# A change to a kernel

A Trainium2 kernel in Tile. Each change is traced through the code before it is run; then its result is given, and at the end why.

## The inputs

From the reference program:

~~~python
D_MODEL = 1024
BATCH = 1
SEQ = 256
DEPTH = 2
CHUNK = 64
HEAD_DIM = 64
ROPE_THETA = 10000.0
EPS = 1e-6
D_FF = 2816
Q_BLOCK = 128
DSA_Q_BLOCK = 32
A_HEADS = D_MODEL // (4 * HEAD_DIM)
A_VDIM = 2 * HEAD_DIM
B_HEADS = D_MODEL // (2 * HEAD_DIM)
IDX_HEADS = 8
IDX_DIM = 32
TOPK_MAX = 256
C_HEADS = D_MODEL // HEAD_DIM
C_LEFT_CHUNKS = 8
MAX_REL = 256
REL_TABLE = MAX_REL + CHUNK
MIX_WIDTH = A_HEADS * A_VDIM + B_HEADS * HEAD_DIM
EVEN_SIZES = (2 * A_HEADS * HEAD_DIM, 2 * A_HEADS * HEAD_DIM, A_HEADS * A_VDIM,
              B_HEADS * HEAD_DIM, B_HEADS * HEAD_DIM, B_HEADS * HEAD_DIM,
              IDX_HEADS * IDX_DIM, IDX_DIM, IDX_HEADS)
EVEN_PROJ = sum(EVEN_SIZES)
EVEN_SPLITS = [sum(EVEN_SIZES[:i + 1]) for i in range(len(EVEN_SIZES) - 1)]
kernel_name = "hybrid_chunk_causal_diff_dsa_band"
_drawn_inputs = setup_inputs
def setup_inputs(seed: int = 0) -> dict:
    key = jax.random.key(seed)
    ks = jax.random.split(key, 12)
    n_even = (DEPTH + 1) // 2
    n_odd = DEPTH // 2
    nrm = jax.random.normal
    f32 = jnp.float32
    return {
        "x": nrm(ks[0], (BATCH, SEQ, D_MODEL), f32),
        "norm_g": 1.0 + 0.01 * nrm(ks[1], (DEPTH, 6, D_MODEL), f32),
        "ffn_wg": nrm(ks[2], (DEPTH, 2, D_MODEL, D_FF), f32) * D_MODEL ** -0.5,
        "ffn_wu": nrm(ks[3], (DEPTH, 2, D_MODEL, D_FF), f32) * D_MODEL ** -0.5,
        "ffn_wd": nrm(ks[4], (DEPTH, 2, D_FF, D_MODEL), f32) * D_FF ** -0.5,
        "even_w_in": nrm(ks[5], (n_even, D_MODEL, EVEN_PROJ), f32) * D_MODEL ** -0.5,
        "even_w_out": nrm(ks[6], (n_even, MIX_WIDTH, D_MODEL), f32) * MIX_WIDTH ** -0.5,
        "even_lambda": 0.1 * nrm(ks[7], (n_even, 4, HEAD_DIM), f32),
        "even_subln": 1.0 + 0.01 * nrm(ks[8], (n_even, A_VDIM), f32),
        "odd_w_in": nrm(ks[9], (n_odd, D_MODEL, 3 * D_MODEL), f32) * D_MODEL ** -0.5,
        "odd_w_out": nrm(ks[10], (n_odd, D_MODEL, D_MODEL), f32) * D_MODEL ** -0.5,
        "odd_rel_bias": 0.1 * nrm(ks[11], (n_odd, C_HEADS, REL_TABLE), f32),
    }
def setup_inputs(seed=0):
    import zlib
    import numpy as np
    out = dict(_drawn_inputs(seed))
    spreads = {}
    factors = {'even_subln': 6.567, 'odd_rel_bias': 3.161}
    for name, (base, spread) in spreads.items():
        noise = np.random.default_rng([zlib.crc32(name.encode()), seed]).standard_normal(out[name].shape)
        drawn = base * np.exp(spread * noise) if base else spread * noise
        out[name] = __import__('jax').numpy.asarray(drawn.astype(out[name].dtype))
    for name, factor in factors.items():
        out[name] = (out[name] * factor).astype(out[name].dtype)
    return out
~~~

## The kernel

This version passes the check below. Parts that the changes do not touch are left out, as marked.

~~~python
import heapq
from contextlib import ExitStack
import concourse.bass as bass
import concourse.tile as tile
from concourse import mybir
from concourse.masks import make_identity
from concourse._compat import with_exitstack
F32 = mybir.dt.float32
F32R = mybir.dt.float32r
AF = mybir.ActivationFunctionType
ALU = mybir.AluOpType
P = 128
S = 256
D = 1024
DFF = 2816
KT = D // P
EPS = 1e-6
NEG = -1.0e30
LAM0 = 0.8 - 0.6
CH = 256
NCH = DFF // CH
TOPK = 64
SLOTS = {"raw": 3, "w": 4, "xT": 2, "t2": 9, "blk": 10, "g": 2, "pt": 2, "ps": 4, "y": 4, "sm": 32}
LAT = {"PE": 0.2, "ACT": 0.07, "DVE": 0.1, "POOL": 0.14, "DMA": 2.0}
PERC = 2.6
LEAD = 9.0
ND = 4
class Ref:
    def __init__(self, make, tag=None, n=1):
        self.make, self.tag, self.n, self.t, self.left = make, tag, n, None, 0
class Plan:
    def __init__(self):
        self.ops, self.pos = [], 0.0
        self.wr, self.rd = {}, {}
    def op(self, eng, us, fn, w=(), r=(), pos=None, after=(), lat=None):
        o = {"eng": eng, "us": us, "fn": fn, "pos": self.pos if pos is None else pos, "out": [], "ready": 0.0,
             "lat": LAT[eng[0]] if lat is None else lat, "id": len(self.ops), "end": None}
        deps = {id(a): a for a in after}
        assert all(k in self.wr for k in r)
        for k in list(r) + list(w):
            if k in self.wr:
                deps[id(self.wr[k])] = self.wr[k]
        for k in w:
            for a in self.rd.get(k, ()):
                deps[id(a)] = a
        for k in w:
            self.wr[k], self.rd[k] = o, []
        for k in r:
            self.rd.setdefault(k, []).append(o)
        o["n"] = len(deps)
        for a in deps.values():
            a["out"].append(o)
        refs = {id(q): q for q in (k[0] if isinstance(k, tuple) else k for k in list(r) + list(w))}
        o["refs"] = [q for q in refs.values() if q.tag]
        for q in o["refs"]:
            q.left += 1
        self.ops.append(o)
        return o
    def main(self, us, fn, w=(), r=()):
        self.last = self.op(("PE",), us, fn, w, r)
        self.pos += us
        return self.last
    def issue(self):
        free = dict(SLOTS)
        eng = {e: 0.6 for e in LAT}
        heap = {e: [] for e in LAT}
        ev, n = [], 0
        todo = len(self.ops)
        def push(o):
            for e in o["eng"]:
                heapq.heappush(heap[e], (o["pos"], o["id"], o))
        def event(t, kind, x):
            nonlocal n
            n += 1
            heapq.heappush(ev, (t, n, kind, x))
# ... lines 76 to 79 left out
        now = 0.0
        while ev:
            now = ev[0][0]
            while ev and ev[0][0] <= now + 1e-9:
                _, _, kind, x = heapq.heappop(ev)
                if kind == "ready":
                    push(x)
                elif kind == "free":
                    free[x.tag] += x.n
            for e in heap:
                if eng[e] > now + 1e-9:
                    continue
                skip, got = [], None
                while heap[e]:
                    z = heapq.heappop(heap[e])
# ... lines 95 to 98 left out
                    fits = all(free[q.tag] >= sum(p.n for p in need if p.tag == q.tag) for q in need)
                    if fits and e != o["eng"][0] and eng[o["eng"][0]] < now + 0.5:
                        fits = False
                    if fits:
                        got = o
                        break
                    skip.append(z)
                for z in skip:
                    heapq.heappush(heap[e], z)
                if got is None:
                    continue
                o = got
                for q in need:
                    free[q.tag] -= q.n
                    q.t = q.make()
                us = o["us"][e] if isinstance(o["us"], dict) else o["us"]
                o["fn"](e) if isinstance(o["us"], dict) else o["fn"]()
                end = eng[e] = o["end"] = now + us
                todo -= 1
                event(end, "", None)
                for d in o["out"]:
                    d["n"] -= 1
                    d["ready"] = max(d["ready"], end + (0.0 if e in d["eng"] else o["lat"]))
                    if d["n"] == 0:
                        event(max(d["ready"], now), "ready", d)
                for q in o["refs"]:
                    q.left -= 1
                    if q.left == 0:
                        event(end + 0.05, "free", q)
        assert todo == 0, [(o["eng"], o["pos"], o["n"], [q.tag for q in o["refs"]])
                           for o in self.ops if o["end"] is None][:20]
        return now
def n_act(n, psum=False, ap=0):
    return (0.05 if psum else 0.09) + n * 0.000833 + 0.093 * ap
def n_dve(n, fast=False):
    return 0.07 + n * (0.00052 if fast else 0.00104)
@with_exitstack
# ... lines 136 to 153 left out
):
    nc = tc.nc
    ctx.enter_context(tc.manual_schedule())
    cp = ctx.enter_context(tc.tile_pool(name="const", bufs=1))
    wp = ctx.enter_context(tc.tile_pool(name="wts", bufs=SLOTS["w"]))
    ap_ = ctx.enter_context(tc.tile_pool(name="acts", bufs=1))
    sp = ctx.enter_context(tc.tile_pool(name="small", bufs=8))
    pp = ctx.enter_context(tc.tile_pool(name="ps", bufs=4, space=bass.MemoryType.PSUM))
    pl = Plan()
    op, main = pl.op, pl.main
    PE, ACT, DVE, POOL, DMA = ("PE",), ("ACT",), ("DVE",), ("POOL",), ("DMA",)
    uid = [0]
    def nm(s):
        uid[0] += 1
        return f"{s}_{uid[0]}"
    def bank(tag="ps"):
        return Ref(lambda: pp.tile([P, 512], F32, tag=tag, name=nm(tag), bufs=SLOTS[tag]), tag)
    def t2():
        return Ref(lambda: ap_.tile([P, 512], F32, tag="t2", name=nm("t2"), bufs=SLOTS["t2"]), "t2")
    def blk(dt=F32R):
        return Ref(lambda: ap_.tile([P, 1024], dt, tag="blk", name=nm("blk"), bufs=SLOTS["blk"]), "blk")
    def sm(w):
        return Ref(lambda: sp.tile([P, w], F32, tag="sm", name=nm("sm"), bufs=SLOTS["sm"], padded_shape=[P, 8]), "sm")
    def const(shape, name):
        q = Ref(None)
        q.t = cp.tile(shape, F32, name=name)
        return q
    class Unit:
        def __init__(self, src, a, b):
            self.src, self.a, self.b = src, a, b
            self.ref = None
            self.step = 512 if (a * b) % 512 == 0 else b
        def start(self):
            f, a, b = self.a * self.b, self.a, self.b
            pos = pl.pos - LEAD
            raw = Ref(lambda: wp.tile([P, 2048], F32, tag="raw", name=nm("raw"), bufs=SLOTS["raw"]), "raw")
            self.ref = Ref(lambda: tuple(wp.tile([P, 2048], F32R, tag="w" + c, name=nm("w" + c)) for c in "hl"), "w")
# ... lines 191 to 196 left out
            for p in range(0, f, self.step):
                sl = slice(p, p + self.step)
                half = 0 if p < f // 2 else 1
                def hi(sl=sl):
                    nc.scalar.copy(self.ref.t[0][:, sl], raw.t[:, sl])
                def lo(e, sl=sl):
                    (nc.vector if e == "DVE" else nc.gpsimd).tensor_sub(
                        self.ref.t[1][:, sl], raw.t[:, sl], self.ref.t[0][:, sl].bitcast(F32))
                i = p // self.step
                op(ACT, n_act(self.step), hi, r=[(raw, half)], w=[(self.ref, i, 0)], pos=pos + i * 0.1)
                op(("DVE", "POOL"), {"DVE": n_dve(self.step), "POOL": 0.11 + self.step * 0.00218}, lo,
                   r=[(raw, half), (self.ref, i, 0)], w=[(self.ref, i, 1)], pos=pos + i * 0.1 + 0.05)
        def part(self, k, c0, c1):
            if self.ref is None:
                self.start()
            i0, i1 = (k * self.b + c0) // self.step, (k * self.b + c1 - 1) // self.step
            keys = [(self.ref, i, j) for i in range(i0, i1 + 1) for j in range(2)]
            return keys, lambda: tuple(z[:, k * self.b + c0:k * self.b + c1] for z in self.ref.t)
    def kp(w2d, c0, c1):
        return w2d[:, c0:c1].rearrange("(k p) c -> p k c", p=P)
    X = [const([P, D], f"X{t}") for t in range(2)]
    HS = (slice(0, 512), slice(512, 1024))
    def load_x(t, h, pos):
        op(DMA, 0.73, lambda: nc.sync.dma_start(X[t].t[:, HS[h]], x[t * P:(t + 1) * P, HS[h]]), w=[(X[t], h)], pos=pos)
    def load_g(l, i, pos, after=()):
        g = Ref(lambda: ap_.tile([P, D], F32, tag="g", name=nm("g"), bufs=SLOTS["g"]), "g")
        src = norm_g[l, i:i + 1, :].partition_broadcast(P)
        if (l, i) == (0, 0):
            op(DMA, 1.45, lambda: nc.sync.dma_start(g.t, src), w=[g], pos=pos)
        else:
            op(POOL, 0.1, lambda: nc.gpsimd.dma_start(g.t, src), w=[g], pos=pos, lat=6.0, after=after)
        return g
    for h in range(2):
        load_x(0, h, -100)
    g00 = load_g(0, 0, -99)
    for h in range(2):
        load_x(1, h, -LEAD - 8 + 2.7)
    nhalf = const([P, 4], "nhalf")
    warm = const([P, 1], "warm")
    ident = const([P, P], "ident")
    op(DVE, 0.05, lambda: nc.vector.memset(nhalf.t, -0.5), w=[nhalf], pos=-100)
    op(ACT, 1.5, lambda: nc.scalar.activation(warm.t, nhalf.t[:, 0:1], AF.Silu), r=[nhalf], w=[warm], pos=-100)
    op(POOL, 0.6, lambda: make_identity(nc, ident.t), w=[ident], pos=-100)
    cmask = const([P, 384], "cmask")
    r64 = const([P, 2, 2, 64], "r64")
    r32 = const([P, 2, 2, 32], "r32")
    subc = const([P, 1], "subc")
    sub8 = const([P, 1], "sub8")
    lt = const([P, 256], "lt")
    selm = const([P, 384], "selm")
    def mask():
        nc.gpsimd.memset(cmask.t, 0.0)
        nc.gpsimd.memset(cmask.t[0:64, 64:128], NEG)
        nc.gpsimd.memset(cmask.t[0:64, 128 + 192:384], NEG)
    def more_consts(after):
        for dst, src in ((r64, rope64), (r32, rope32), (subc, e_sub.rearrange("a d -> d a")),
                         (lt, e_lam.rearrange("a b -> (a b)").unsqueeze(0).partition_broadcast(P))):
            op(POOL, 0.1, lambda d=dst, s=src: nc.gpsimd.dma_start(d.t, s), w=[dst], lat=6.0, after=after)
        op(POOL, 0.7, mask, w=[cmask], after=after)
        op(POOL, 0.2, lambda: nc.gpsimd.tensor_scalar(sub8.t, subc.t, 1.0 - LAM0, None, op0=ALU.mult), r=[subc], w=[sub8])
    def split(dst, wk, src, rk, n, scale=None, sk=(), psum=True, pos=None):
        def hi():
            h = dst()[0]
            if scale is None:
                nc.scalar.copy(h, src())
            else:
                nc.scalar.activation(h, src(), AF.Copy, scale=scale() if callable(scale) else scale)
        def lo():
            h, l = dst()
            if scale is None:
                nc.vector.tensor_sub(l, src(), h.bitcast(F32))
            else:
                nc.vector.scalar_tensor_tensor(l, src(), scale() if callable(scale) else scale, h.bitcast(F32),
                                               op0=ALU.mult, op1=ALU.subtract)
        op(ACT, n_act(n, psum, int(callable(scale))), hi, r=list(rk) + list(sk), w=wk[0], pos=pos)
        op(DVE, n_dve(n), lo, r=list(rk) + list(sk) + wk[0], w=wk[1], pos=pos)
    def mm3(o, a, b, start, stop):
        (ah, al), (bh, bl) = a, b
        nc.tensor.matmul(o, ah, bh, start=start, stop=False)
        nc.tensor.matmul(o, ah, bl, start=False, stop=False)
        nc.tensor.matmul(o, al, bh, start=False, stop=stop)
    def transposes(src, rk, nblk, pos=None):
        b = bank()
        def f():
            s = src()
            for k in range(nblk):
                nc.tensor.transpose(b.t[:, k * P:(k + 1) * P], s[:, k * P:(k + 1) * P], ident.t)
        op(PE, 0.111 * nblk, f, r=list(rk) + [ident], w=[b], pos=pos)
        return b
    def new_xT():
        return Ref(lambda: tuple(ap_.tile([P, KT, S], F32R, tag="xT" + c, name=nm("xT" + c), bufs=SLOTS["xT"])
                                 for c in "hl"), "xT")
    def xk(xT, t, h):
        return [(xT, t, h, 0), (xT, t, h, 1)]
    def rstd(s, ep, pos):
        def v():
            nc.vector.tensor_scalar(s.t[:, 2:3], s.t[:, 0:1], s.t[:, 1:2], ep, op0=ALU.add, op1=ALU.add)
        op(DVE, 0.13, v, r=[(s, 0), (s, 1)], w=[(s, 2)], pos=pos)
        def p():
            nc.gpsimd.tensor_tensor(s.t[:, 3:4], s.t[:, 2:3], nhalf.t[:, 0:1], op=ALU.pow)
        op(POOL, 0.46, p, r=[(s, 2), nhalf], w=[(s, 3)], pos=pos)
    def prenorm(t, xT, g):
        pos = pl.pos
        s = sm(4)
        xn = []
        for h in range(2):
            q = t2()
            def sq(h=h, q=q):
                nc.scalar.activation(q.t, X[t].t[:, HS[h]], AF.Square, scale=1.0 / 32, accum_out=s.t[:, h:h + 1])
            op(ACT, n_act(512, ap=1), sq, r=[(X[t], h)], w=[(s, h), q], pos=pos)
            z = t2()
            xn.append(z)
            def mg(h=h, z=z):
                nc.vector.tensor_mul(z.t, X[t].t[:, HS[h]], g.t[:, HS[h]])
            op(DVE, n_dve(512), mg, r=[(X[t], h), g], w=[z], pos=pos + 0.02)
        rstd(s, EPS, pos)
        for h in range(2):
            def sc(h=h):
                nc.vector.tensor_scalar(xn[h].t, xn[h].t, s.t[:, 3:4], None, op0=ALU.mult)
            op(DVE, n_dve(512, True) + 0.06, sc, r=[(s, 3)], w=[xn[h]], pos=pos)
        for h in range(2):
            b = transposes(lambda h=h: xn[h].t, [xn[h]], 4, pos)
            k = xk(xT, t, h)
            split(lambda h=h: tuple(z[:, h * 4:h * 4 + 4, t * P:(t + 1) * P] for z in xT.t), ([k[0]], [k[1]]),
                  lambda b=b: b.t.rearrange("p (k c) -> p k c", c=P), [b], 512, pos=pos)
    def postnorm(t, y, g, half):
        pos = pl.pos - 1.3
        s = sm(4)
        sc = (1.0 / 16) if half else (1.0 / 32)
        yg = []
        for h in range(2):
            q = t2()
            def sq(h=h, q=q):
                nc.scalar.activation(q.t, y[h].t, AF.Square, scale=sc, accum_out=s.t[:, h:h + 1])
            op(ACT, n_act(512, True, 1), sq, r=[y[h]], w=[(s, h), q], pos=pos)
            z = t2()
            yg.append(z)
            def mg(h=h, z=z):
                nc.vector.tensor_mul(z.t, y[h].t, g.t[:, HS[h]])
            op(DVE, n_dve(512), mg, r=[y[h], g], w=[z], pos=pos + 0.01)
        rstd(s, 4 * EPS if half else EPS, pos)
        for h in range(2):
            def up(h=h):
                nc.vector.scalar_tensor_tensor(X[t].t[:, HS[h]], yg[h].t, s.t[:, 3:4], X[t].t[:, HS[h]],
                                               op0=ALU.mult, op1=ALU.add)
            op(DVE, n_dve(512) + 0.06, up, r=[yg[h], (s, 3)], w=[(X[t], h)], pos=pos)
    def down(t, unit, lhs, lk, y, kt0, first, last):
        for n in range(2):
            for k in range(2):
                wk, w = unit.part(k, n * 512, (n + 1) * 512)
                def f(n=n, k=k, w=w):
                    mm3(y[t][n].t, tuple(z[:, kt0 + k, t * P:(t + 1) * P] for z in lhs()), w(),
                        first and k == 0, last and k == 1)
                main(0.648, f, r=wk + lk, w=[y[t][n]])
    def new_y():
        return [[bank("y") for _ in range(2)] for _ in range(2)]
    def ffn(l, j, xT, nxt):
        U = [[Unit(kp(w[l, j], c * CH, (c + 1) * CH), KT, CH) for w in (wg, wu)] for c in range(NCH)]
        Dn = [Unit(kp(wd[l, j, c * CH:(c + 1) * CH, :], 0, D), 2, D) for c in range(NCH)]
        hT = [blk() for _ in range(NCH)]
        def hv(c):
            return tuple(hT[c].t[:, i * 512:(i + 1) * 512].rearrange("p (k c) -> p k c", c=S) for i in range(2))
        def hk(c, t):
            return [(hT[c], t, 0), (hT[c], t, 1)]
        def tok(c, t):
            b, s = bank(), t2()
            for i in range(2):
                for k in range(KT):
                    wk, w = U[c][i].part(k, 0, CH)
                    def f(i=i, k=k, w=w):
                        mm3(b.t[:, i * CH:(i + 1) * CH], tuple(z[:, k, t * P:(t + 1) * P] for z in xT.t), w(),
                            k == 0, k == KT - 1)
                    main(0.327, f, r=wk + xk(xT, t, k // 4), w=[(b, i)])
            op(ACT, n_act(CH, True), lambda: nc.scalar.activation(s.t[:, :CH], b.t[:, :CH], AF.Silu),
               r=[(b, 0), (b, 1)], w=[s])
            op(DVE, n_dve(CH), lambda: nc.vector.tensor_mul(s.t[:, :CH], s.t[:, :CH], b.t[:, CH:]), r=[(b, 1)], w=[s])
            b2 = transposes(lambda: s.t, [s], 2)
            k = hk(c, t)
            split(lambda: tuple(z[:, :, t * P:(t + 1) * P] for z in hv(c)), ([k[0]], [k[1]]),
                  lambda: b2.t[:, :S].rearrange("p (k c) -> p k c", c=P), [b2], S)
        def gate_up(c):
            s = t2()
            for i in range(2):
                b = bank()
                for m in range(2):
                    for k in range(KT):
                        wk, w = U[c][i].part(k, m * P, (m + 1) * P)
                        def f(b=b, m=m, k=k, w=w):
                            mm3(b.t[:, m * S:(m + 1) * S], w(), tuple(z[:, k, :] for z in xT.t), k == 0, k == KT - 1)
                        main(0.327, f, r=wk + xk(xT, 0, k // 4) + xk(xT, 1, k // 4), w=[b])
                if i == 0:
                    op(ACT, n_act(512, True), lambda b=b: nc.scalar.activation(s.t, b.t, AF.Silu), r=[b], w=[s])
                else:
                    op(DVE, n_dve(512), lambda b=b: nc.vector.tensor_mul(s.t, s.t, b.t), r=[b], w=[s])
            k = hk(c, 0), hk(c, 1)
            split(lambda: hv(c), ([k[0][0], k[1][0]], [k[0][1], k[1][1]]),
                  lambda: s.t.rearrange("p (k c) -> p k c", c=S), [s], 512, psum=False)
        for t in range(2):
            for c in range(2):
                tok(c, t)
        y = new_y()
        for c in range(2, NCH):
            gate_up(c)
            if c < NCH - ND + 2:
                for t in range(2):
                    down(t, Dn[c - 2], lambda c=c: hv(c - 2), hk(c - 2, t), y, 0, c == 2, False)
        for t in range(2):
            for c in range(NCH - ND, NCH):
                down(t, Dn[c], lambda c=c: hv(c), hk(c, t), y, 0, False, c == NCH - 1)
            nxt(t, y[t])
    KL = (P, S)
    C0 = (0, P)
    QS = tuple(slice(C0[t], C0[t] + KL[t]) for t in range(2))
    def pair(w2d, c0, c1):
        return [Unit(kp(w2d[kh * 512:(kh + 1) * 512, :], c0, c1), 4, c1 - c0) for kh in range(2)]
    def proj_x(us, xT, t, n):
        b = bank()
        for kk in range(KT):
            wk, w = us[kk // 4].part(kk % 4, 0, n)
            def f(kk=kk, w=w):
                mm3(b.t[:, :n], tuple(z[:, kk, t * P:(t + 1) * P] for z in xT.t), w(), kk == 0, kk == KT - 1)
            main(0.648 * n / 512, f, r=wk + xk(xT, t, kk // 4), w=[b])
        return b
    def rope(b, tab, t, n, half):
        g = n // (2 * half)
        a, r = t2(), t2()
        v4 = lambda q: q.t[:, :n].rearrange("p (g two h) -> p g two h", two=2, h=half)
        def c1():
            c = tab.t[:, t, 0, :].rearrange("p (two h) -> p two h", two=2).unsqueeze(1).to_broadcast([P, g, 2, half])
            nc.vector.tensor_mul(v4(a), v4(b), c)
        op(DVE, n_dve(n), c1, r=[b, tab], w=[a])
        def c2(i):
            s = tab.t[:, t, 1, i * half:(i + 1) * half].unsqueeze(1).to_broadcast([P, g, half])
            nc.vector.tensor_mul(v4(r)[:, :, i, :], v4(b)[:, :, 1 - i, :], s)
        for i in range(2):
            op(DVE, n_dve(n // 2), lambda i=i: c2(i), r=[b, tab], w=[(r, i)])
        op(POOL, 0.11 + n * 0.00218, lambda: nc.gpsimd.tensor_add(a.t[:, :n], a.t[:, :n], r.t[:, :n]),
           r=[(r, 0), (r, 1)], w=[a])
        return a
    class HL:
        def __init__(self, c):
            self.c = c
            self.q = Ref(lambda: tuple(blk().make() for _ in range(2)), "blk", 2)
        def v(self):
            return tuple(z.rearrange("p (k c) -> p k c", c=self.c) for z in self.q.t)
        def k(self, i):
            return [(self.q, i, 0), (self.q, i, 1)]
    def proj_rope(us, xT, t, dst, scale):
        a = rope(proj_x(us, xT, t, 512), r64, t, 512, 32)
        b = transposes(lambda: a.t, [a], 4)
        k = dst.k(t)
        split(lambda: tuple(z[:, :, t * P:(t + 1) * P] for z in dst.v()), ([k[0]], [k[1]]),
              lambda: b.t.rearrange("p (k c) -> p k c", c=P), [b], 512, scale)
    def proj_v(us, xT, t, dst):
        b = proj_x(us, xT, t, 512)
        k = dst.k(t)
        split(lambda: tuple(z[:, t, :] for z in dst.v()), ([k[0]], [k[1]]), lambda: b.t, [b], 512)
    def scores(q, k, keys, r0, blkq, pos, after):
        b = bank()
        def f():
            for t in range(2):
                mm3(b.t[:, QS[t]], tuple(z[r0:r0 + 64, blkq, t * P:(t + 1) * P] for z in q()),
                    tuple(z[r0:r0 + 64, blkq, 0:KL[t]] for z in k()), True, True)
        op(PE, 0.66, f, r=keys, w=[b], pos=pos, after=after)
        return b
    def soft(b, madd, mk, r, c, pos):
        e = t2()
        mx = sm(2)
        for t in range(2):
            def mxf(t=t):
                nc.vector.tensor_tensor_reduce(e.t[:, QS[t]], b.t[:, QS[t]], madd(t), -1.0, 1e38, ALU.add, ALU.min,
                                               mx.t[:, t:t + 1])
            op(DVE, n_dve(KL[t]), mxf, r=[b] + mk, w=[(e, t), (mx, t)], pos=pos)
            def ex(t=t):
                nc.scalar.activation(e.t[:, QS[t]], e.t[:, QS[t]], AF.Exp, bias=mx.t[:, t:t + 1], scale=-1.0,
                                     accum_out=r.t[:, c + t:c + t + 1])
            op(ACT, n_act(KL[t], ap=2), ex, r=[(mx, t)], w=[(e, t), (r, c + t)], pos=pos)
        return e
    def transp_p(e, pos):
        b = transposes(lambda: e.t, [(e, 0), (e, 1)], 3, pos)
        z = Ref(lambda: ap_.tile([P, 768], F32R, tag="pt", name=nm("pt"), bufs=SLOTS["pt"]), "pt")
        split(lambda: (z.t[:, 0:384], z.t[:, 384:768]), ([(z, 0)], [(z, 1)]), lambda: b.t[:, 0:384], [b], 384, pos=pos)
        return z, pl.ops[-3]
    def head(q, k, keys, r0, blkq, madd, mk, v, vk, vcol, ob, hh, pos, after):
        b = scores(q, k, keys, r0, blkq, pos, after)
        r, ri = sm(2), sm(2)
# ... lines 483 to 485 left out
            def nr(t=t):
                nc.vector.tensor_scalar(e.t[:, QS[t]], e.t[:, QS[t]], ri.t[:, t:t + 1], None, op0=ALU.mult)
# ... lines 488 to 495 left out
        op(PE, 0.66, pv, r=[(z, 0), (z, 1)] + vk, w=[(ob, hh)], pos=pos)
        return tr
    def evac_pair(ob, oT, bi, rev, pos):
        for hh in range(2):
            rs = slice(hh * 64, hh * 64 + 64)
            def dst(rs=rs):
                o = [z[rs, bi, :] for z in oT.t]
                return [q.rearrange("p (t c) -> p t c", c=P)[:, :, ::-1] for q in o] if rev else o
            def src(rs=rs, hh=hh):
                s = ob.t[rs, hh * S:(hh + 1) * S]
                return s.rearrange("p (t c) -> p t c", c=P) if rev else s
            split(dst, ([(oT, bi, hh, 0)], [(oT, bi, hh, 1)]), src, [(ob, 0), (ob, 1)], S, pos=pos)
    def ok(oT, bi):
        return [(oT, bi, hh, j) for hh in range(2) for j in range(2)]
    def out_proj(us, oT, y, t, i):
        down(t, us[i], lambda: oT.t, ok(oT, 2 * i) + ok(oT, 2 * i + 1), y, 2 * i, i == 0, i == 3)
    def even(xT, nxt):
# ... lines 513 to 515 left out
        iT, aq, ak, av, bq, bk, bv = HL(256), HL(256), HL(256), HL(512), HL(256), HL(256), HL(512)
# ... lines 517 to 530 left out
        def select(t):
            kl, sl = KL[t], QS[t]
            ik = iT.k(0) + iT.k(1)
            for g in range(4):
                b, rl = bank(), t2()
                rs = slice(32 * g, 32 * g + 32)
                def f(b=b, rs=rs):
                    for i in range(2):
                        mm3(b.t[:, i * kl:(i + 1) * kl], tuple(z[rs, i, t * P:(t + 1) * P] for z in iT.v()),
                            tuple(z[rs, 2, 0:kl] for z in iT.v()), True, True)
                op(PE, 0.66, f, r=ik, w=[b])
                op(ACT, n_act(2 * kl, True), lambda b=b, rl=rl: nc.scalar.activation(rl.t[:, :2 * kl], b.t[:, :2 * kl], AF.Relu),
                   r=[b], w=[rl])
                for i in range(2):
                    h = 4 * i + g
                    def acc(h=h, i=i, rl=rl, z=g + i == 0):
                        nc.vector.scalar_tensor_tensor(sc[0].t[:, sl], rl.t[:, i * kl:(i + 1) * kl], wI[t].t[:, h:h + 1],
                                                       cmask.t[:, sl] if z else sc[0].t[:, sl], op0=ALU.mult, op1=ALU.add)
                    op(DVE, n_dve(kl) + 0.06, acc, r=[rl, wI[t], cmask], w=[(sc[0], t)])
            m8 = const([P, 8], f"m8_{t}")
            for r in range(TOPK // 8):
                a, b = sc[r % 2], sc[1 - r % 2]
                pos = pl.pos + 10 + 14 * t + 1.5 * r
                op(DVE, n_dve(kl), lambda a=a: nc.vector.max(m8.t, a.t[:, sl]), r=[(a, t)], w=[m8], pos=pos)
                op(DVE, n_dve(kl), lambda a=a, b=b: nc.vector.match_replace(b.t[:, sl], m8.t, a.t[:, sl], -3.0e38),
                   r=[m8, (a, t)], w=[(b, t)], pos=pos)
            op(DVE, n_dve(kl, True), lambda b=b: nc.vector.tensor_scalar(selm.t[:, sl], b.t[:, sl], -2.0e38, NEG, op0=ALU.is_gt,
                                                                    op1=ALU.mult), r=[(b, t)], w=[(selm, t)], pos=pos)
# ... lines 559 to 565 left out
        op(DVE, 0.4, lam, r=[lt], w=[jl, (ls, 0)], after=[pl.last])
        for t in range(2):
            idx(t)
            proj_rope(ua[0], xT, t, aq, 0.125)
        p0 = pl.pos
        for t in range(2):
            proj_rope(ua[1], xT, t, ak, None)
            select(t)
        op(ACT, 1.4, lambda: nc.scalar.activation(ls.t[:, 2:4], ls.t[:, 0:2], AF.Exp), r=[(ls, 0)], w=[(ls, 1)],
           after=[pl.last])
        op(DVE, 0.1, lambda: nc.vector.tensor_scalar(nlam.t, ls.t[:, 3:4], ls.t[:, 2:3], -LAM0, op0=ALU.subtract,
                                                     op1=ALU.add), r=[(ls, 1)], w=[nlam])
        oT = new_xT()
        oA = [bank("y") for _ in range(2)]
        akeys = aq.k(0) + aq.k(1) + ak.k(0) + ak.k(1)
        cm = lambda t: cmask.t[:, QS[t]]
        trs = []
# ... lines 583 to 597 left out
                def nr(t=t, e=es[0], ri=ri):
                    nc.vector.tensor_scalar(e.t[:, QS[t]], e.t[:, QS[t]], ri.t[:, t:t + 1], None, op0=ALU.mult)
# ... lines 600 to 614 left out
        pn = pos + 6.0
        for t in range(2):
            ss, jk = sm(8), t2()
            for h in range(4):
                def sq(h=h, ss=ss, jk=jk, t=t):
                    nc.scalar.activation(jk.t[:, h * P:(h + 1) * P], oA[t].t[:, h * P:(h + 1) * P], AF.Square,
                                         accum_out=ss.t[:, h:h + 1])
                op(ACT, n_act(P, True, 1), sq, r=[oA[t]], w=[(jk, h), (ss, h)], pos=pn)
            def fin(ss=ss):
                nc.vector.tensor_scalar(ss.t[:, 0:4], ss.t[:, 0:4], 1.0 / 128, EPS, op0=ALU.mult, op1=ALU.add)
            op(DVE, 0.08, fin, w=[(ss, h) for h in range(4)], pos=pn)
            op(POOL, 0.95, lambda ss=ss: nc.gpsimd.tensor_tensor(ss.t[:, 4:8], ss.t[:, 0:4], nhalf.t, op=ALU.pow),
               r=[(ss, h) for h in range(4)] + [nhalf], w=[(ss, 4)], pos=pn)
            def scl(ss=ss, jk=jk, t=t):
                nc.vector.tensor_mul(jk.t.rearrange("p (h c) -> p h c", c=P), oA[t].t.rearrange("p (h c) -> p h c", c=P),
                                     ss.t[:, 4:8].unsqueeze(2).to_broadcast([P, 4, P]))
            op(DVE, n_dve(512), scl, r=[(ss, 4), oA[t]], w=[(jk, h) for h in range(4)], pos=pn)
            b = transposes(lambda jk=jk: jk.t, [(jk, h) for h in range(4)], 4, pn)
            split(lambda t=t: tuple(z[:, 0:4, t * P:(t + 1) * P] for z in oT.t),
                  ([(oT, bi, t, 0) for bi in range(4)], [(oT, bi, t, 1) for bi in range(4)]),
# ... lines 635 to 645 left out
        for pr in range(4):
            ob = bank()
            for hh in range(2):
                i = 2 * pr + hh
                pos = pB + i * 2.8
                trs.append(head(bq.v, bk.v, bkeys, hh * 64, pr, lambda t: selm.t[:, QS[t]], [(selm, 0), (selm, 1)],
                                bv.v, bv.k(0) + bv.k(1), pr * P, ob, hh, pos, trs[i - 2:i - 1] if i > 1 else ()))
            evac_pair(ob, oT, 4 + pr, False, pos)
        out_all(uo, oT, y, nxt)
    def out_all(uo, oT, y, nxt):
        for t, i in ((0, 0), (0, 1), (1, 0), (0, 2), (0, 3)):
            out_proj(uo, oT, y, t, i)
        nxt(0, y[0])
        for i in range(1, 4):
            out_proj(uo, oT, y, 1, i)
        nxt(1, y[1])
    def odd(xT, nxt):
        uv = [pair(ow_in, 2048 + i * 512, 2560 + i * 512) for i in range(2)]
        uqk = [[Unit(kp(ow_in, j * 1024 + g * 256, j * 1024 + (g + 1) * 256), KT, 256) for j in range(2)] for g in range(4)]
        uo = [Unit(kp(ow_out[i * 256:(i + 1) * 256, :], 0, D), 2, D) for i in range(4)]
        v = [HL(512) for _ in range(2)]
        for t in range(2):
            for i in range(2):
                proj_v(uv[i], xT, t, v[i])
        oT = new_xT()
        def proj_qk(g):
            o = []
            for u, scale in zip(uqk[g], (0.125, None)):
                b, z = bank(), blk()
                for m in range(2):
                    for k in range(KT):
                        wk, w = u.part(k, m * P, (m + 1) * P)
                        def f(b=b, m=m, k=k, w=w):
                            mm3(b.t[:, m * S:(m + 1) * S], w(), tuple(q[:, k, :] for q in xT.t), k == 0, k == KT - 1)
                        main(0.327, f, r=wk + xk(xT, 0, k // 4) + xk(xT, 1, k // 4), w=[b])
                rv = lambda q, s=scale: q[:, :, ::-1] if s else q
                split(lambda z=z, rv=rv: tuple(rv(z.t[:, i * 512:(i + 1) * 512].rearrange("p (m c) -> p m c", c=P))
                                               for i in range(2)), ([(z, 0)], [(z, 1)]),
                      lambda b=b: b.t.rearrange("p (m c) -> p m c", c=P), [b], 512, scale)
                o.append(z)
            return o
        def bias_of(g, pos, after):
            bt = [t2(), blk(F32)]
            vs = []
            for t in range(2):
                vw = lambda t=t: bt[t].t.rearrange("p (h c) -> p h c", c=KL[t])
                def ld(t=t, vw=vw):
                    src = bass.AP(tensor=relb.tensor, offset=relb.offset + 4 * g * 384 + P - t * P + 1,
                                  ap=[[1, P], [384, 4], [1, KL[t]]])
                    nc.gpsimd.dma_start(vw(), src)
                op(POOL, 0.1, ld, w=[bt[t]], pos=pos, lat=6.0, after=after)
                op(POOL, 0.25, lambda t=t, vw=vw: nc.gpsimd.memset(vw()[64:P, :, KL[t] - 64:KL[t]], NEG), w=[bt[t]], pos=pos)
                vs.append(vw)
            return bt, vs
        y = new_y()
        trs = []
        def attend(g, qk, per, tag, mark):
            p0 = pl.pos
            bt, vs = bias_of(g, p0 - 14, [mark])
            qv = [lambda z=z: tuple(z.t[:, i * 512:(i + 1) * 512].rearrange("p (m c) -> p m c", c=S) for i in range(2))
                  for z in qk]
            keys = [(z, i) for z in qk for i in range(2)]
            for m in range(2):
                pr = 2 * g + m
                ob = bank(tag)
                for hh in range(2):
                    i = 2 * m + hh
                    pos = p0 + i * per
                    vv = v[pr // 4]
                    trs.append(head(qv[0], qv[1], keys, hh * 64, m, lambda t, i=i: vs[t]()[:, i, :], bt, vv.v,
                                    vv.k(0) + vv.k(1), (pr % 4) * P, ob, hh, pos, trs[-2:-1]))
                evac_pair(ob, oT, pr, True, pos)
        for g in range(4):
            mark = pl.last
            attend(g, proj_qk(g), PERC, "ps", mark)
        out_all(uo, oT, y, nxt)
    xT = new_xT()
# ... lines 723 to 726 left out
    for l in range(2):
        for p in range(3):
            last = (l, p) == (1, 2)
            gp = load_g(l, 2 * p + 1, pl.pos, [pl.last] if pl.pos else [trunk0])
            gn = None if last else load_g(*((l, 2 * p + 2) if p < 2 else (1, 0)), pl.pos, [pl.last] if pl.pos else [trunk0])
            z = None if last else new_xT()
            def nxt(t, y, gp=gp, gn=gn, z=z, p=p):
                postnorm(t, y, gp, p != 1)
                if z is not None:
                    prenorm(t, z, gn)
                else:
                    for h in range(2):
                        op(DMA, 0.73, lambda h=h: nc.sync.dma_start(out[t * P:(t + 1) * P, HS[h]], X[t].t[:, HS[h]]),
                           r=[(X[t], h)])
            if p == 1:
# ... lines 742 to 746 left out
def kernel(**inputs):
# ... lines 748 to 779 left out
    for name, v in arr.items():
        v = _np.ascontiguousarray(v)
        arrays[f"in_{name}_dram"] = v
        args.append(nc.dram_tensor(f"in_{name}_dram", v.shape, mybir.dt.from_np(v.dtype), kind="ExternalInput").ap())
    args.append(nc.dram_tensor("out_0_dram", (S, D), F32, kind="ExternalOutput").ap())
# ... lines 785 to 789 left out
~~~

## The check

Each version is built for the chip and then run in the instruction-level simulator with its race detector on. The run must end, and the outputs must be finite and agree with the reference within bounds. A version can fail by a data race, a semaphore race, a deadlock, NaN or inf, wrong values, a read of memory that it has not written, or a refusal by the build. The simulator fills memory that was never written with NaN and refuses most reads of bytes that still belong to an earlier tile. Tile gives a tile its slot at its first write; tiles of one tag take their slots in the order in which the code first writes them, while other ready work may be reordered; a deadlock over slots is found when the kernel is built.

## Change 1, to the kernel above

~~~diff
--- before.py
+++ after.py
@@ -22,18 +22,23 @@
 TOPK = 64
 SLOTS = {"raw": 3, "w": 4, "xT": 2, "t2": 9, "blk": 10, "g": 2, "pt": 2, "ps": 4, "y": 4, "sm": 32}
 LAT = {"PE": 0.2, "ACT": 0.07, "DVE": 0.1, "POOL": 0.14, "DMA": 2.0}
+OWN = {"PE": 0.0, "ACT": 0.13, "DVE": 0.13, "POOL": 0.13, "DMA": 0.0}
 PERC = 2.6
 LEAD = 9.0
+WARM = 3
+CHAIN = 0.0
+HOLD = 0.6
 ND = 4
 class Ref:
     def __init__(self, make, tag=None, n=1):
         self.make, self.tag, self.n, self.t, self.left = make, tag, n, None, 0
 class Plan:
     def __init__(self):
-        self.ops, self.pos = [], 0.0
+        self.ops, self.pos, self.urgent = [], 0.0, False
         self.wr, self.rd = {}, {}
     def op(self, eng, us, fn, w=(), r=(), pos=None, after=(), lat=None):
         o = {"eng": eng, "us": us, "fn": fn, "pos": self.pos if pos is None else pos, "out": [], "ready": 0.0,
+             "urgent": self.urgent,
              "lat": LAT[eng[0]] if lat is None else lat, "id": len(self.ops), "end": None}
         deps = {id(a): a for a in after}
         assert all(k in self.wr for k in r)
@@ -65,6 +70,7 @@
         eng = {e: 0.6 for e in LAT}
         heap = {e: [] for e in LAT}
         ev, n = [], 0
+        soon = {e: [] for e in LAT}
         todo = len(self.ops)
         def push(o):
             for e in o["eng"]:
@@ -84,6 +90,8 @@
                 _, _, kind, x = heapq.heappop(ev)
                 if kind == "ready":
                     push(x)
+                    if x["urgent"]:
+                        soon[x["eng"][0]].remove(x["ready"])
                 elif kind == "free":
                     free[x.tag] += x.n
             for e in heap:
@@ -103,6 +111,9 @@
                         got = o
                         break
                     skip.append(z)
+                if got and not got["urgent"] and any(t < now + HOLD for t in soon[e]):
+                    skip.append(z)
+                    got = None
                 for z in skip:
                     heapq.heappush(heap[e], z)
                 if got is None:
@@ -118,9 +129,12 @@
                 event(end, "", None)
                 for d in o["out"]:
                     d["n"] -= 1
-                    d["ready"] = max(d["ready"], end + (0.0 if e in d["eng"] else o["lat"]))
+                    d["ready"] = max(d["ready"], end + (OWN[e] if d["eng"] == (e,) else o["lat"]))
                     if d["n"] == 0:
-                        event(max(d["ready"], now), "ready", d)
+                        d["ready"] = max(d["ready"], now)
+                        event(d["ready"], "ready", d)
+                        if d["urgent"]:
+                            soon[d["eng"][0]].append(d["ready"])
                 for q in o["refs"]:
                     q.left -= 1
                     if q.left == 0:
@@ -221,10 +235,7 @@
     def load_g(l, i, pos, after=()):
         g = Ref(lambda: ap_.tile([P, D], F32, tag="g", name=nm("g"), bufs=SLOTS["g"]), "g")
         src = norm_g[l, i:i + 1, :].partition_broadcast(P)
-        if (l, i) == (0, 0):
-            op(DMA, 1.45, lambda: nc.sync.dma_start(g.t, src), w=[g], pos=pos)
-        else:
-            op(POOL, 0.1, lambda: nc.gpsimd.dma_start(g.t, src), w=[g], pos=pos, lat=6.0, after=after)
+        op(DMA, 1.45, lambda: nc.sync.dma_start(g.t, src), w=[g], pos=pos, after=after)
         return g
     for h in range(2):
         load_x(0, h, -100)
@@ -237,6 +248,10 @@
     op(DVE, 0.05, lambda: nc.vector.memset(nhalf.t, -0.5), w=[nhalf], pos=-100)
     op(ACT, 1.5, lambda: nc.scalar.activation(warm.t, nhalf.t[:, 0:1], AF.Silu), r=[nhalf], w=[warm], pos=-100)
     op(POOL, 0.6, lambda: make_identity(nc, ident.t), w=[ident], pos=-100)
+    busy, bb = t2(), bank()
+    op(DVE, 0.3, lambda: nc.vector.memset(busy.t, 0.0), w=[busy], pos=-100)
+    for i in range(WARM):
+        op(PE, 1.0, lambda: nc.tensor.matmul(bb.t, busy.t[:, 0:P], busy.t, start=True, stop=True), r=[busy], w=[bb], pos=-100)
     cmask = const([P, 384], "cmask")
     r64 = const([P, 2, 2, 64], "r64")
     r32 = const([P, 2, 2, 32], "r32")
@@ -251,9 +266,9 @@
     def more_consts(after):
         for dst, src in ((r64, rope64), (r32, rope32), (subc, e_sub.rearrange("a d -> d a")),
                          (lt, e_lam.rearrange("a b -> (a b)").unsqueeze(0).partition_broadcast(P))):
-            op(POOL, 0.1, lambda d=dst, s=src: nc.gpsimd.dma_start(d.t, s), w=[dst], lat=6.0, after=after)
-        op(POOL, 0.7, mask, w=[cmask], after=after)
-        op(POOL, 0.2, lambda: nc.gpsimd.tensor_scalar(sub8.t, subc.t, 1.0 - LAM0, None, op0=ALU.mult), r=[subc], w=[sub8])
+            op(DMA, 0.5, lambda d=dst, s=src: nc.sync.dma_start(d.t, s), w=[dst], pos=40.0)
+        op(POOL, 0.7, mask, w=[cmask], pos=60.0)
+        op(POOL, 0.2, lambda: nc.gpsimd.tensor_scalar(sub8.t, subc.t, 1.0 - LAM0, None, op0=ALU.mult), r=[subc], w=[sub8], pos=60.0)
     def split(dst, wk, src, rk, n, scale=None, sk=(), psum=True, pos=None):
         def hi():
             h = dst()[0]
@@ -270,6 +285,21 @@
                                                op0=ALU.mult, op1=ALU.subtract)
         op(ACT, n_act(n, psum, int(callable(scale))), hi, r=list(rk) + list(sk), w=wk[0], pos=pos)
         op(DVE, n_dve(n), lo, r=list(rk) + list(sk) + wk[0], w=wk[1], pos=pos)
+    def products(o, a, ak, unit, n, w):
+        ops = []
+        for k in range(KT):
+            wk, b = unit(k)
+            ops.append((k, wk, b))
+        for part in range(2):
+            for k, wk, b in ops:
+                def f(k=k, b=b, part=part):
+                    (ah, al), (bh, bl) = a(k), b()
+                    if part == 0:
+                        nc.tensor.matmul(o(), ah, bh, start=k == 0, stop=False)
+                        nc.tensor.matmul(o(), ah, bl, start=False, stop=False)
+                    else:
+                        nc.tensor.matmul(o(), al, bh, start=False, stop=k == KT - 1)
+                main(n * 0.000425 * (2 - part), f, r=(wk if part == 0 else wk[:1]) + [ak(k)[part]], w=w)
     def mm3(o, a, b, start, stop):
         (ah, al), (bh, bl) = a, b
         nc.tensor.matmul(o, ah, bh, start=start, stop=False)
@@ -289,14 +319,14 @@
     def xk(xT, t, h):
         return [(xT, t, h, 0), (xT, t, h, 1)]
     def rstd(s, ep, pos):
-        def v():
-            nc.vector.tensor_scalar(s.t[:, 2:3], s.t[:, 0:1], s.t[:, 1:2], ep, op0=ALU.add, op1=ALU.add)
-        op(DVE, 0.13, v, r=[(s, 0), (s, 1)], w=[(s, 2)], pos=pos)
-        def p():
+        op(DVE, 0.07, lambda: nc.vector.tensor_scalar(s.t[:, 2:3], s.t[:, 0:1], ep, None, op0=ALU.add),
+           r=[(s, 0)], w=[(s, 2)], pos=pos)
+        op(POOL, 0.11, lambda: nc.gpsimd.tensor_add(s.t[:, 2:3], s.t[:, 2:3], s.t[:, 1:2]), r=[(s, 1)], w=[(s, 2)], pos=pos)
+        def power():
             nc.gpsimd.tensor_tensor(s.t[:, 3:4], s.t[:, 2:3], nhalf.t[:, 0:1], op=ALU.pow)
-        op(POOL, 0.46, p, r=[(s, 2), nhalf], w=[(s, 3)], pos=pos)
+        op(POOL, 0.46, power, r=[(s, 2), nhalf], w=[(s, 3)], pos=pos)
     def prenorm(t, xT, g):
-        pos = pl.pos
+        pos = pl.pos - CHAIN
         s = sm(4)
         xn = []
         for h in range(2):
@@ -320,7 +350,7 @@
             split(lambda h=h: tuple(z[:, h * 4:h * 4 + 4, t * P:(t + 1) * P] for z in xT.t), ([k[0]], [k[1]]),
                   lambda b=b: b.t.rearrange("p (k c) -> p k c", c=P), [b], 512, pos=pos)
     def postnorm(t, y, g, half):
-        pos = pl.pos - 1.3
+        pos = pl.pos - CHAIN
         s = sm(4)
         sc = (1.0 / 16) if half else (1.0 / 32)
         yg = []
@@ -328,12 +358,12 @@
             q = t2()
             def sq(h=h, q=q):
                 nc.scalar.activation(q.t, y[h].t, AF.Square, scale=sc, accum_out=s.t[:, h:h + 1])
-            op(ACT, n_act(512, True, 1), sq, r=[y[h]], w=[(s, h), q], pos=pos)
+            o = op(ACT, n_act(512, True, 1), sq, r=[y[h]], w=[(s, h), q], pos=pos)
             z = t2()
             yg.append(z)
             def mg(h=h, z=z):
                 nc.vector.tensor_mul(z.t, y[h].t, g.t[:, HS[h]])
-            op(DVE, n_dve(512), mg, r=[y[h], g], w=[z], pos=pos + 0.01)
+            op(DVE, n_dve(512), mg, r=[y[h], g], w=[z], pos=pos + 0.01, after=[o])
         rstd(s, 4 * EPS if half else EPS, pos)
         for h in range(2):
             def up(h=h):
@@ -348,6 +378,7 @@
                     mm3(y[t][n].t, tuple(z[:, kt0 + k, t * P:(t + 1) * P] for z in lhs()), w(),
                         first and k == 0, last and k == 1)
                 main(0.648, f, r=wk + lk, w=[y[t][n]])
+    last_silu = [None]
     def new_y():
         return [[bank("y") for _ in range(2)] for _ in range(2)]
     def ffn(l, j, xT, nxt):
@@ -361,12 +392,8 @@
         def tok(c, t):
             b, s = bank(), t2()
             for i in range(2):
-                for k in range(KT):
-                    wk, w = U[c][i].part(k, 0, CH)
-                    def f(i=i, k=k, w=w):
-                        mm3(b.t[:, i * CH:(i + 1) * CH], tuple(z[:, k, t * P:(t + 1) * P] for z in xT.t), w(),
-                            k == 0, k == KT - 1)
-                    main(0.327, f, r=wk + xk(xT, t, k // 4), w=[(b, i)])
+                products(lambda i=i: b.t[:, i * CH:(i + 1) * CH], lambda k: tuple(z[:, k, t * P:(t + 1) * P] for z in xT.t),
+                         lambda k: xk(xT, t, k // 4), lambda k, i=i: U[c][i].part(k, 0, CH), CH, [(b, i), (b, "g")])
             op(ACT, n_act(CH, True), lambda: nc.scalar.activation(s.t[:, :CH], b.t[:, :CH], AF.Silu),
                r=[(b, 0), (b, 1)], w=[s])
             op(DVE, n_dve(CH), lambda: nc.vector.tensor_mul(s.t[:, :CH], s.t[:, :CH], b.t[:, CH:]), r=[(b, 1)], w=[s])
@@ -385,7 +412,7 @@
                             mm3(b.t[:, m * S:(m + 1) * S], w(), tuple(z[:, k, :] for z in xT.t), k == 0, k == KT - 1)
                         main(0.327, f, r=wk + xk(xT, 0, k // 4) + xk(xT, 1, k // 4), w=[b])
                 if i == 0:
-                    op(ACT, n_act(512, True), lambda b=b: nc.scalar.activation(s.t, b.t, AF.Silu), r=[b], w=[s])
+                    last_silu[0] = op(ACT, n_act(512, True), lambda b=b: nc.scalar.activation(s.t, b.t, AF.Silu), r=[b], w=[s])
                 else:
                     op(DVE, n_dve(512), lambda b=b: nc.vector.tensor_mul(s.t, s.t, b.t), r=[b], w=[s])
             k = hk(c, 0), hk(c, 1)
@@ -411,11 +438,8 @@
         return [Unit(kp(w2d[kh * 512:(kh + 1) * 512, :], c0, c1), 4, c1 - c0) for kh in range(2)]
     def proj_x(us, xT, t, n):
         b = bank()
-        for kk in range(KT):
-            wk, w = us[kk // 4].part(kk % 4, 0, n)
-            def f(kk=kk, w=w):
-                mm3(b.t[:, :n], tuple(z[:, kk, t * P:(t + 1) * P] for z in xT.t), w(), kk == 0, kk == KT - 1)
-            main(0.648 * n / 512, f, r=wk + xk(xT, t, kk // 4), w=[b])
+        products(lambda: b.t[:, :n], lambda k: tuple(z[:, k, t * P:(t + 1) * P] for z in xT.t),
+                 lambda k: xk(xT, t, k // 4), lambda k: us[k // 4].part(k % 4, 0, n), n, [b])
         return b
     def rope(b, tab, t, n, half):
         g = n // (2 * half)
@@ -459,6 +483,9 @@
                     tuple(z[r0:r0 + 64, blkq, 0:KL[t]] for z in k()), True, True)
         op(PE, 0.66, f, r=keys, w=[b], pos=pos, after=after)
         return b
+    last_exp = [None]
+    def table(fn, after):
+        op(ACT, 1.4, lambda: nc.scalar.activation(warm.t, nhalf.t[:, 0:1], fn), r=[nhalf], w=[warm], after=after)
     def soft(b, madd, mk, r, c, pos):
         e = t2()
         mx = sm(2)
@@ -470,7 +497,7 @@
             def ex(t=t):
                 nc.scalar.activation(e.t[:, QS[t]], e.t[:, QS[t]], AF.Exp, bias=mx.t[:, t:t + 1], scale=-1.0,
                                      accum_out=r.t[:, c + t:c + t + 1])
-            op(ACT, n_act(KL[t], ap=2), ex, r=[(mx, t)], w=[(e, t), (r, c + t)], pos=pos)
+            last_exp[0] = op(ACT, n_act(KL[t], ap=2), ex, r=[(mx, t)], w=[(e, t), (r, c + t)], pos=pos)
         return e
     def transp_p(e, pos):
         b = transposes(lambda: e.t, [(e, 0), (e, 1)], 3, pos)
@@ -538,7 +565,7 @@
                     for i in range(2):
                         mm3(b.t[:, i * kl:(i + 1) * kl], tuple(z[rs, i, t * P:(t + 1) * P] for z in iT.v()),
                             tuple(z[rs, 2, 0:kl] for z in iT.v()), True, True)
-                op(PE, 0.66, f, r=ik, w=[b])
+                op(PE, 0.6 if t == 0 else 0.66, f, r=ik, w=[b], pos=pl.pos + 1.3 * g)
                 op(ACT, n_act(2 * kl, True), lambda b=b, rl=rl: nc.scalar.activation(rl.t[:, :2 * kl], b.t[:, :2 * kl], AF.Relu),
                    r=[b], w=[rl])
                 for i in range(2):
@@ -572,7 +599,7 @@
             proj_rope(ua[1], xT, t, ak, None)
             select(t)
         op(ACT, 1.4, lambda: nc.scalar.activation(ls.t[:, 2:4], ls.t[:, 0:2], AF.Exp), r=[(ls, 0)], w=[(ls, 1)],
-           after=[pl.last])
+           after=[last_silu[0]])
         op(DVE, 0.1, lambda: nc.vector.tensor_scalar(nlam.t, ls.t[:, 3:4], ls.t[:, 2:3], -LAM0, op0=ALU.subtract,
                                                      op1=ALU.add), r=[(ls, 1)], w=[nlam])
         oT = new_xT()
@@ -618,11 +645,10 @@
             for h in range(4):
                 def sq(h=h, ss=ss, jk=jk, t=t):
                     nc.scalar.activation(jk.t[:, h * P:(h + 1) * P], oA[t].t[:, h * P:(h + 1) * P], AF.Square,
-                                         accum_out=ss.t[:, h:h + 1])
+                                         scale=128 ** -0.5, accum_out=ss.t[:, h:h + 1])
                 op(ACT, n_act(P, True, 1), sq, r=[oA[t]], w=[(jk, h), (ss, h)], pos=pn)
-            def fin(ss=ss):
-                nc.vector.tensor_scalar(ss.t[:, 0:4], ss.t[:, 0:4], 1.0 / 128, EPS, op0=ALU.mult, op1=ALU.add)
-            op(DVE, 0.08, fin, w=[(ss, h) for h in range(4)], pos=pn)
+            op(DVE, 0.08, lambda ss=ss: nc.vector.tensor_scalar(ss.t[:, 0:4], ss.t[:, 0:4], EPS, None, op0=ALU.add),
+               w=[(ss, h) for h in range(4)], pos=pn)
             op(POOL, 0.95, lambda ss=ss: nc.gpsimd.tensor_tensor(ss.t[:, 4:8], ss.t[:, 0:4], nhalf.t, op=ALU.pow),
                r=[(ss, h) for h in range(4)] + [nhalf], w=[(ss, 4)], pos=pn)
             def scl(ss=ss, jk=jk, t=t):
@@ -653,6 +679,7 @@
             evac_pair(ob, oT, 4 + pr, False, pos)
         out_all(uo, oT, y, nxt)
     def out_all(uo, oT, y, nxt):
+        table(AF.Silu, [last_exp[0]])
         for t, i in ((0, 0), (0, 1), (1, 0), (0, 2), (0, 3)):
             out_proj(uo, oT, y, t, i)
         nxt(0, y[0])
@@ -660,6 +687,7 @@
             out_proj(uo, oT, y, 1, i)
         nxt(1, y[1])
     def odd(xT, nxt):
+        table(AF.Exp, [last_silu[0]])
         uv = [pair(ow_in, 2048 + i * 512, 2560 + i * 512) for i in range(2)]
         uqk = [[Unit(kp(ow_in, j * 1024 + g * 256, j * 1024 + (g + 1) * 256), KT, 256) for j in range(2)] for g in range(4)]
         uo = [Unit(kp(ow_out[i * 256:(i + 1) * 256, :], 0, D), 2, D) for i in range(4)]
@@ -692,8 +720,8 @@
                 def ld(t=t, vw=vw):
                     src = bass.AP(tensor=relb.tensor, offset=relb.offset + 4 * g * 384 + P - t * P + 1,
                                   ap=[[1, P], [384, 4], [1, KL[t]]])
-                    nc.gpsimd.dma_start(vw(), src)
-                op(POOL, 0.1, ld, w=[bt[t]], pos=pos, lat=6.0, after=after)
+                    nc.sync.dma_start(vw(), src)
+                op(DMA, 0.75 * (t + 1), ld, w=[bt[t]], pos=pos, after=after)
                 op(POOL, 0.25, lambda t=t, vw=vw: nc.gpsimd.memset(vw()[64:P, :, KL[t] - 64:KL[t]], NEG), w=[bt[t]], pos=pos)
                 vs.append(vw)
             return bt, vs
@@ -731,10 +759,12 @@
             gn = None if last else load_g(*((l, 2 * p + 2) if p < 2 else (1, 0)), pl.pos, [pl.last] if pl.pos else [trunk0])
             z = None if last else new_xT()
             def nxt(t, y, gp=gp, gn=gn, z=z, p=p):
+                pl.urgent = True
                 postnorm(t, y, gp, p != 1)
                 if z is not None:
                     prenorm(t, z, gn)
-                else:
+                pl.urgent = False
+                if z is None:
                     for h in range(2):
                         op(DMA, 0.73, lambda h=h: nc.sync.dma_start(out[t * P:(t + 1) * P, HS[h]], X[t].t[:, HS[h]]),
                            r=[(X[t], h)])
~~~

### Trace

1. The diff in order.
- Constants `OWN`, `WARM`, `CHAIN`, `HOLD`; an `urgent` field on each op; a `soon` list per engine in `issue`, with a hold on non-urgent ops.
- A same-engine delay `OWN[e]` in the model.
- `load_g` goes to the sync queue (tag g).
- `busy` (t2) and `bb` (ps) carry three warm-up matmuls.
- `more_consts` loads go to sync at pos 40; the mask and `sub8` sit at pos 60.
- New `products` serves `tok` and `proj_x`; `rstd` is split over DVE and POOL.
- `prenorm` and `postnorm` positions change, and `mg` comes after `sq`.
- `last_silu`, `last_exp` and `table` are new; select's PE ops get their own positions.
- The 1/128 moves into the Square's scale; the bias loads move to sync; `pl.urgent` is set around the norms.

2. `soon`. Can `soon[...].remove(x["ready"])` miss its value? The append happens when `d["n"] == 0`, after `d["ready"] = max(d["ready"], now)`, and the event carries that same number. No later parent can change it, since none is left. An urgent op with no parent at all would reach the ready path without an append if lines 76 to 79 use events; those lines are left out. Every urgent op comes from `postnorm` or `prenorm`. The `sq` ops read `y[h]` or `X[t]`, `mg` reads the same plus g, `rstd` reads s, and the transposes read `xn`. Each has a parent, so the unseen lines do not matter here.

3. Hold. `if got and not got["urgent"] and any(t < now + HOLD ...)` appends `z`, the entry just popped before `break`, so it is got's own entry and goes back on the heap. Could an engine then sleep for ever? The entry in `soon` exists only while its ready event is in `ev`. Say now=100.0 and t=100.4: the event at 100.4 removes it and the engine is examined again. If the urgent op does not fit, the entry is already gone and other ops may go. For an `lo` op on ("DVE","POOL"), POOL may refuse because DVE is free, but DVE takes it after that event. Nothing is lost.

4. `OWN` alters simulated times, and with them which ready op `issue` picks next. The calls to `o["fn"]` still follow every parent in one global order, and real waits come from the tracked accesses of each tile. A wrong estimate costs time, not the order of ops that depend on each other.

5. Warm-up. `busy.t` is [128,512] F32, memset before the matmuls that read it (`r=[busy]`). The output is 512 fp32 columns, 2 KiB, one bank, with start and stop true. Matmul 1 takes a ps slot and matmul 3 is the last reference, so the bank and the t2 slot free themselves. Nobody reads `bb`. The operands are in SBUF and the output in PSUM: legal.

6. `products` in `tok`. Bank b holds columns 0:256 (i=0) and 256:512 (i=1). The Trainium skill's PSUM page says that a `first_mm` matmul clears the written-bits of the whole 2 KiB bank over its quadrants, so could i=1's start fall between i=0's matmuls? Each group has 8 part-0 ops and 8 part-1 ops. Its trips are:
- k=0 part 0: ah·bh with start, then ah·bl.
- k=4 part 0: no start.
- k=7 part 0: no stop.
- k=0 part 1: al·bh adds.
- k=7 part 1: stop.

All 32 ops write `(b, "g")`, so i=1's k=0 depends on i=0's final op. The groups are never open together. The same PSUM page states that matmul writes land in issue order. The Silu reads `(b, 0)` and `(b, 1)`, whose last writers are the two final ops.

7. Keys in `products`. Part 0 uses ah, bh and bl: it reads `xk(...)[0]` and the whole wk. Part 1 uses al and bh: `xk(...)[1]` and `wk[:1]`. Does `wk[:1]` cover all of bh? For width 256 the step is 512, and k=3 gives i0=768//512=1, i1=1023//512=1. For pair units of width 512, k=3 gives 3 and 3. For a width where 4·b is not a multiple of 512, the step is b and again i0=i1=k. So one hi key suffices, and it is first in the list. The widths in `idx` are left out. In `proj_x` all eight `part` calls come before the mains, so both units of a pair start together; two of the four w slots cover them, and their lower positions keep them ahead of later units.

8. Bank pressure. `tok(0,0)` and `tok(1,0)` may each hold a ps bank while waiting for half 1 of xT's t=0, whose transpose needs a bank too. That is two held of four, and the transposes of the two halves become ready almost together. The t=1 toks need t=1's half 0, which comes later in the plan. Filling all four would need t=1 half 0 before t=0 half 1, against position order.

9. Select. With `pos=pl.pos + 1.3 * g` the last op lies 3.9 behind, less than one 512-wide projection (8·0.648=5.18). iT's blk slots are therefore released before the projections can fill all four banks. g=0 keeps the lowest position, so the accumulation chain on `(sc[0], t)` starts first.

10. `rstd`. DVE writes column 2 = s0+ep. POOL then adds column 1 in place with `r=[(s, 1)], w=[(s, 2)]`, after the DVE writer through the w key, and pow reads `(s, 2)`. The value s0+s1+ep is unchanged. All operands are SBUF [P,1], legal for GpSimd.

11. Sub-norm. Scale 128^-0.5 inside Square gives sum/128, and the next op adds only EPS. Before, it was sum·(1/128)+EPS. The value agrees.

12. DMA moves. The DMA page ties casts to the GpSimd queue. The destinations g, `t2`, `blk(F32)`, r64, r32, subc and lt are F32; the host arrays behind r64 and r32 come from `rope_tab`, which is left out, and `sub8` and `lt` come from float inputs. Norm 0's broadcast already used sync with the same form. The bias source is `[[1,P],[384,4],[1,KL]]`, with a contiguous last dim and 512 rows of at most 1 KiB, far below 65,535 descriptors per engine. Its memset writes the same key `bt[t]` after the load, so the NEG block stays on top. The dropped `after` on the constants only lets them load early: they are untagged, written once, and planned before their readers, as the assert on `self.wr` demands.

13. `table`. Could `last_exp[0]` or `last_silu[0]` be None? Phase p=0 runs `ffn`, which sets `last_silu` in `gate_up` before `even` uses it; `out_all` follows the heads, whose softmax sets `last_exp` (the call inside `head` is left out, but `soft` is the printed Exp producer). `warm` is rewritten and has no reader; its input nhalf is -0.5, so the result is finite. The lambda Exp still reads `(ls, 0)`.

14. `postnorm`: `after=[o]` points backwards, so it makes no cycle. `urgent` is cleared before the output DMAs, which still read `(X[t], h)`.

15. Weighing. No printed line leaves a read unordered, a value changed or a slot cycle closed. The riskiest new access is the second group's start in `tok`'s shared bank, closed by `[(b, i), (b, "g")]`. What remains is slot pressure under the new order and the lines left out. The forecast is a pass.

Verdict before the run: it passes the check (chance of passing: 87 in 100).

### Result

The version passed the check.

## Why change 1 passed

A near version was refused by the build:

~~~text
ValueError: I-118: Engine Pool is invalid for TensorScalarPtr instruction. Must be DVE. A scalar_tensor_tensor runs only on the Vector engine (DVE), and the compiler refuses the program. Use nc.vector.scalar_tensor_tensor
  line 815, in kernel: trunk_kernel(tc, *args)
  line 775, in trunk_kernel: pl.issue()
  line 126, in issue: o["fn"](e) if isinstance(o["us"], dict) else o["fn"]()
  line 326, in power: nc.gpsimd.scalar_tensor_tensor(s.t[:, 3:4], s.t[:, 1:2], s.t[:, 2:3], nhalf.t[:, 0:1], op0=ALU.add, op1=ALU.pow)
~~~

From that version to this one:

~~~diff
--- before.py
+++ after.py
@@ -320,10 +320,10 @@
         return [(xT, t, h, 0), (xT, t, h, 1)]
     def rstd(s, ep, pos):
-        def add():
-            nc.gpsimd.tensor_scalar(s.t[:, 2:3], s.t[:, 0:1], ep, None, op0=ALU.add)
-        op(POOL, 0.1, add, r=[(s, 0)], w=[(s, 2)], pos=pos)
+        op(DVE, 0.07, lambda: nc.vector.tensor_scalar(s.t[:, 2:3], s.t[:, 0:1], ep, None, op0=ALU.add),
+           r=[(s, 0)], w=[(s, 2)], pos=pos)
+        op(POOL, 0.11, lambda: nc.gpsimd.tensor_add(s.t[:, 2:3], s.t[:, 2:3], s.t[:, 1:2]), r=[(s, 1)], w=[(s, 2)], pos=pos)
         def power():
-            nc.gpsimd.scalar_tensor_tensor(s.t[:, 3:4], s.t[:, 1:2], s.t[:, 2:3], nhalf.t[:, 0:1], op0=ALU.add, op1=ALU.pow)
-        op(POOL, 0.1, power, r=[(s, 1), (s, 2), nhalf], w=[(s, 3)], pos=pos)
+            nc.gpsimd.tensor_tensor(s.t[:, 3:4], s.t[:, 2:3], nhalf.t[:, 0:1], op=ALU.pow)
+        op(POOL, 0.46, power, r=[(s, 2), nhalf], w=[(s, 3)], pos=pos)
     def prenorm(t, xT, g):
         pos = pl.pos - CHAIN
@@ -648,7 +648,8 @@
                                          scale=128 ** -0.5, accum_out=ss.t[:, h:h + 1])
                 op(ACT, n_act(P, True, 1), sq, r=[oA[t]], w=[(jk, h), (ss, h)], pos=pn)
-            def fin(ss=ss):
-                nc.gpsimd.scalar_tensor_tensor(ss.t[:, 4:8], ss.t[:, 0:4], EPS, nhalf.t, op0=ALU.add, op1=ALU.pow)
-            op(POOL, 0.1, fin, r=[(ss, h) for h in range(4)] + [nhalf], w=[(ss, 4)], pos=pn)
+            op(DVE, 0.08, lambda ss=ss: nc.vector.tensor_scalar(ss.t[:, 0:4], ss.t[:, 0:4], EPS, None, op0=ALU.add),
+               w=[(ss, h) for h in range(4)], pos=pn)
+            op(POOL, 0.95, lambda ss=ss: nc.gpsimd.tensor_tensor(ss.t[:, 4:8], ss.t[:, 0:4], nhalf.t, op=ALU.pow),
+               r=[(ss, h) for h in range(4)] + [nhalf], w=[(ss, 4)], pos=pn)
             def scl(ss=ss, jk=jk, t=t):
                 nc.vector.tensor_mul(jk.t.rearrange("p (h c) -> p h c", c=P), oA[t].t.rearrange("p (h c) -> p h c", c=P),
~~~

The easiest place to break was `rstd`, where the sum of the two halves moves to Pool. This version uses a plain two-input form, `nc.gpsimd.tensor_add(s.t[:, 2:3], s.t[:, 2:3], s.t[:, 1:2])`, with the EPS added first on DVE by `nc.vector.tensor_scalar`. The power stays in `nc.gpsimd.tensor_tensor(..., op=ALU.pow)`, the form the kernel had before the change. All operands lie in SBUF. The key `(s, 2)` orders the DVE write, the Pool add and the power.

The near version fused add and power into `nc.gpsimd.scalar_tensor_tensor`. The build stopped at that call in `power` with "Engine Pool is invalid for TensorScalarPtr instruction. Must be DVE". The sub-norm `fin` held the same form; the build never reached it, so its refusal is likely but not run. Here it is a DVE add followed by a Pool `tensor_tensor`.

The deciding rule, that `scalar_tensor_tensor` runs only on the Vector engine, comes from the message. The other main risk, two accumulation groups in one bank in `tok`, is closed by `[(b, i), (b, "g")]`: the second group's start waits for the first group's last matmul.

On a chip. No chip run of this version is shown, and a pass in the simulator leaves that open.

The trace in hindsight. Step 10 covers the deciding lines, but calls them legal only because the operands are SBUF [P,1]; the refused form had such operands too, so the instruction form decides.

Step 1 is false where it says that the `prenorm` positions change: `CHAIN` is 0.0, so `pl.pos - CHAIN` equals the old `pl.pos`, and only `postnorm` moves, by 1.3.

Step 9 is false at "8·0.648=5.18": `proj_x` now uses `products`, giving 512·0.000425·3 = 0.6528 per k and 5.22 for eight. Its "g=0 keeps the lowest position, so the accumulation chain" starts first names the wrong cause: the write key `(sc[0], t)` fixes that order.

Step 12 lists `sub8` among the loads; it is computed on Pool from `subc`.

Steps 8 and 9 guess at slot order, and step 8 leaves out `bb`; the pass settles that no slot deadlock arises. Steps 12 and 13 lean on left-out lines.

To carry over. When small arithmetic moves to Pool or is fused there, check that the engine accepts that instruction form, not only that its operands lie in SBUF; `scalar_tensor_tensor` is refused on Pool.
